# A change to a kernel

A Trainium2 kernel in Tile. Each change is traced through the code before it is run; then its result is given, and at the end why.

## The inputs

From the reference program:

~~~python
D_MODEL = 1024
BATCH = 1
SEQ = 1024
DEPTH = 1
HG_EXPAND = 128
HG_HEADS = D_MODEL // HG_EXPAND
HG_DK = HG_EXPAND
HG_DV = D_MODEL // HG_HEADS
HG_QK = HG_HEADS * HG_DK
HG_WIDTH = HG_HEADS * HG_DV
HG_CHUNK = 64
RET_HEADS = D_MODEL // 256
RET_DK = D_MODEL // RET_HEADS
RET_DV = 2 * RET_DK
RET_QK = RET_HEADS * RET_DK
RET_WIDTH = RET_HEADS * RET_DV
RET_CHUNK = 128
ROPE_BASE = 10000.0
D_FF = 4 * D_MODEL
DEEPNORM_ALPHA = (2 * DEPTH) ** 0.25
DEEPNORM_BETA = (8 * DEPTH) ** -0.25
LN_EPS = 1e-5
HEAD_NORM_EPS = 1e-6
ADA_SCALE = 0.1
IN_SIZES = (HG_QK, HG_QK, HG_WIDTH, HG_WIDTH,
            RET_QK, RET_QK, RET_WIDTH, RET_WIDTH,
            D_MODEL, D_MODEL)
IN_WIDTH = sum(IN_SIZES)
kernel_name = "hgrn2_retention_gated_hybrid_deepnorm_adaln"
_drawn_inputs = setup_inputs
def setup_inputs(seed: int = 0) -> dict:
    key = jax.random.key(seed)
    ks = jax.random.split(key, 20)
    f32 = jnp.float32
    def nrm(k, shape, scale):
        return jax.random.normal(k, shape, f32) * scale
    x = nrm(ks[0], (BATCH, SEQ, D_MODEL), 1.0)
    c = nrm(ks[1], (BATCH, D_MODEL), 1.0)
    positions = jnp.broadcast_to(jnp.arange(SEQ, dtype=jnp.int32), (BATCH, SEQ))
    lb_logits = nrm(ks[2], (DEPTH, HG_QK), 0.5)
    w_ada = nrm(ks[3], (DEPTH, D_MODEL, 6 * D_MODEL), ADA_SCALE * D_MODEL ** -0.5)
    b_ada = nrm(ks[4], (DEPTH, 6 * D_MODEL), 0.01)
    w_in = nrm(ks[5], (DEPTH, D_MODEL, IN_WIDTH), D_MODEL ** -0.5)
    w_pa = nrm(ks[6], (DEPTH, HG_WIDTH, D_MODEL), HG_WIDTH ** -0.5)
    w_pb = nrm(ks[7], (DEPTH, RET_WIDTH, D_MODEL), RET_WIDTH ** -0.5)
    w_o = nrm(ks[8], (DEPTH, D_MODEL, D_MODEL), DEEPNORM_BETA * D_MODEL ** -0.5)
    ln1_g = 1.0 + nrm(ks[9], (DEPTH, D_MODEL), 0.02)
    ln1_b = nrm(ks[10], (DEPTH, D_MODEL), 0.02)
    w_up = nrm(ks[11], (DEPTH, D_MODEL, D_FF), D_MODEL ** -0.5)
    b_up = nrm(ks[12], (DEPTH, D_FF), 0.02)
    w_down = nrm(ks[13], (DEPTH, D_FF, D_MODEL), DEEPNORM_BETA * D_FF ** -0.5)
    b_down = nrm(ks[14], (DEPTH, D_MODEL), 0.02)
    ln2_g = 1.0 + nrm(ks[15], (DEPTH, D_MODEL), 0.02)
    ln2_b = nrm(ks[16], (DEPTH, D_MODEL), 0.02)
    return {"x": x, "c": c, "positions": positions, "lb_logits": lb_logits,
            "w_ada": w_ada, "b_ada": b_ada, "w_in": w_in, "w_pa": w_pa, "w_pb": w_pb,
            "w_o": w_o, "ln1_g": ln1_g, "ln1_b": ln1_b, "w_up": w_up, "b_up": b_up,
            "w_down": w_down, "b_down": b_down, "ln2_g": ln2_g, "ln2_b": ln2_b}
def setup_inputs(seed=0):
    import zlib
    import numpy as np
    out = dict(_drawn_inputs(seed))
    spreads = {}
    factors = {'b_ada': 4.632,
     'ln1_g': 2.721,
     'ln1_b': 2.771,
     'b_up': 4.681,
     'b_down': 18.06,
     'ln2_g': 8.215,
     'ln2_b': 8.181}
    for name, (base, spread) in spreads.items():
        noise = np.random.default_rng([zlib.crc32(name.encode()), seed]).standard_normal(out[name].shape)
        drawn = base * np.exp(spread * noise) if base else spread * noise
        out[name] = __import__('jax').numpy.asarray(drawn.astype(out[name].dtype))
    for name, factor in factors.items():
        out[name] = (out[name] * factor).astype(out[name].dtype)
    return out
~~~

## The kernel

This version passes the check below. Parts that the changes do not touch are left out, as marked.

~~~python
import math
from contextlib import ExitStack
from itertools import chain, islice
import numpy as np
import concourse.bass as bass
import concourse.tile as tile
from concourse import mybir
F32 = mybir.dt.float32
F32R = mybir.dt.float32r
I32 = mybir.dt.int32
U8 = mybir.dt.uint8
AF = mybir.ActivationFunctionType
ALU = mybir.AluOpType
PSUM = bass.MemoryType.PSUM
DRAM = bass.MemoryType.DRAM
P = 128
T = 1024
D = 1024
KT = D // P
HH = 8
RH = 4
DFF = 4 * D
FT = DFF // P
ALPHA = 2.0 ** 0.25
LN_EPS = 1e-5
HEAD_EPS = 1e-6
C_HQ, C_HF, C_HI, C_HG = 0, 1024, 2048, 3072
C_RQ, C_RK, C_RV, C_RG = 4096, 5120, 6144, 8192
C_GA, C_GB = 10240, 11264
B_ADA, B_C, B_G1, B_B1, B_UP, B_LB = 0, 48, 56, 64, 72, 104
N_ROWS = 112
S_SHIFT1, S_SCALE1, S_GATE1, S_SHIFT2, S_SCALE2, S_GATE2 = range(6)
K_ID, K_CAUSAL, K_THETA, K_VSC, K_OSC = 0, 128, 256, 257, 289
N_CONST = 321
DOWN_TAIL = 8
N_LARGE = 14
H_SIZES = (2, 8, 32)
N_MASK = P + 64 + 3 * 384
ADA_WITH = (1, 2)
ADA_AT = (3, 5, 7, 9, 20, 22, 24, 26, 40, 43, 58, 61)
ROT_AT = (13, 17, 21)
N_SMALL = 15
H_SEVEN = (0,)
GB_N, H_LOAD = 5, 5
H_FILL = 63
PB_END, R1_N, R1_AT = 85, 3, 72
ADA_ORDER = [(s, g) for s in (S_GATE2, S_GATE1, S_SCALE2, S_SHIFT2) for g in range(4)]
H_DEFER = ((1, 2), (2, 3))
H_STEPS = 9
def constants():
    c = np.zeros((P, N_CONST), np.float32)
    c[:, K_ID:K_ID + P] = np.eye(P, dtype=np.float32)
    j = np.arange(P)[:, None]
    i = np.arange(P)[None, :]
    c[:, K_CAUSAL:K_CAUSAL + P] = (i >= j).astype(np.float32)
    lin = np.arange(P, dtype=np.float32) * np.float32(1.0 / (P - 1))
    lin[-1] = 1.0
    c[:, K_THETA] = (10000.0 ** (-lin.astype(np.float64))).astype(np.float32)
    lg = np.log1p(-np.exp2(np.float32(-5.0) - np.arange(RH, dtype=np.float32))).astype(np.float32)
    for h in range(RH):
        for n in range(T // P):
            t = n * P + np.arange(P)
            c[:, K_VSC + h * 8 + n] = np.exp(float(lg[h]) * (512 - t)) / 16.0
            c[:, K_OSC + h * 8 + n] = np.exp(float(lg[h]) * (t - 512))
    m = np.zeros((P, N_MASK), np.uint8)
    m[:, :P] = np.eye(P, dtype=np.float32)
    r = np.arange(64)[None, :]
    m[:, P:P + 64] = (j % 2 == 0) & (j // 2 == r)
    for n, s in enumerate(H_SIZES):
        half, quad = j // s % 4, j // (4 * s) == r // (2 * s)
        for i, f in enumerate((r // s % 2 * 2, 1, 0)):
            o = P + 64 + 384 * n + 128 * i
            m[:, o:o + 64] = m[:, o + 64:o + 128] = (half == f) & quad
    return c, m
def weave(a, b, na, nb):
    da = db = False
    ia = ib = 0
    while not (da and db):
        if not da and (db or ia * nb <= ib * na):
            ia += 1
            da = next(a, a) is a
        elif not db:
            ib += 1
            db = next(b, b) is b
def mix(*parts):
    order = sorted((a + (b - a) * (i + 0.5) / n, j) for j, (g, n, a, b) in enumerate(parts) for i in range(n))
    for _, j in order:
        next(parts[j][0], None)
def drain(g):
    for _ in g:
        pass
LINE = 256
class Pool:
    def __init__(self, pool):
        self.pool = pool
    def tile(self, shape, dtype=F32, **kw):
        n, size = math.prod(shape[1:]), 1 if dtype == U8 else 4
        full = -(-n * size // LINE) * LINE // size
        if full == n:
            return self.pool.tile(list(shape), dtype, **kw)
        t = self.pool.tile([shape[0], full], dtype, **kw)[:, :n]
        return t if len(shape) == 2 else t.rearrange("p (a b) -> p a b", a=shape[1])
class Trunk:
# ... lines 104 to 126 left out
    def e2(self, dt=F32):
        return self.xp.tile([P, 512], dt, tag="e", bufs=N_SMALL, name=self.uid("e"))
    def e4(self, dt=F32):
        return self.xp.tile([P, T], dt, tag="fk", bufs=4, name=self.uid("fk"))
# ... lines 131 to 139 left out
    def mm3(self, out, wh, wl, uh, ul, start, stop, more=False):
        mm = self.nc.tensor.matmul
        r = mm(out, wh, uh, start=start, stop=False, skip_group_check=more)
        mm(out, wh, ul, start=False, stop=False, skip_group_check=more)
        return r, mm(out, wl, uh, start=False, stop=stop, skip_group_check=more)
# ... lines 145 to 191 left out
    def specs_R(self, groups, extra):
        V = self.nc.vector
        flat = lambda a: a.rearrange("p (a b) -> p a b", a=4)
        lo, up = slice(0, 512), slice(512, 1024)
# ... lines 196 to 266 left out
    def _split_to(self, n):
        while self.w_split < min(n, len(self.w_tiles)):
# ... lines 269 to 287 left out
            elif place == "R":
                hi, lo = (self.wr.tile([P, 1024], F32R, tag="raw", bufs=4, name=self.uid("wr")) for _ in (0, 1))
            else:
                hi = self.wp.tile([P, 1024], F32R, tag="wh", bufs=3, name=self.uid("wh"))
                lo = self.wp.tile([P, 1024], F32R, tag="wl", bufs=3, name=self.uid("wl"))
# ... lines 293 to 296 left out
    def W(self, key, k=8, ahead=2):
        assert self.w_tiles[self.w_next][1] == key, (self.w_tiles[self.w_next][1], key)
        place = self.w_tiles[self.w_next][2]
        self._split_to(self.w_next + 1 + ahead)
        r = self.w_done.pop(self.w_next)
        self.w_next += 1
        if place in ("raw", "s"):
            return r
        hi, lo = r
        v = (lambda x: x.rearrange("p (k c) -> p k c", k=k))
        return v(hi), v(lo)
    def dense_T(self, wh, wl, half, rhs=None, tag="d"):
        rhs = rhs or self.ublk
        pd = self.ps(tag)
        for k in range(KT):
            uh, ul = rhs(k, half)
            self.mm3(pd, wh[:, k], wl[:, k], uh, ul, k == 0, k == KT - 1)
        return pd
# ... lines 315 to 320 left out
    def combos(self, Bf, tp):
# ... lines 322 to 328 left out
        yield from self.combine("T1", t1)
# ... lines 330 to 336 left out
        yield from self.combine("T2", t2)
        yield from self.combine("T3", t3)
        yield from self.combine("T4", t4)
    def product(self, pd, key, name, cb, first):
        wh, wl = self.W(key + (name,), ahead=4)
        uh, ul = self.cb[cb]
        for k in range(4):
            self.mm3(pd, wh[:, k], wl[:, k], uh[:, k], ul[:, k], first and k == 0, k == 3, more=not first)
    def et(self):
        return self.ev.tile([P, 512], F32, tag="e", bufs=self.e_bufs, name=self.uid("e"))
    def keep(self, src):
        t = self.et()
        self.nc.scalar.activation(t, src, AF.Copy)
        return t
    def seven(self, groups):
# ... lines 352 to 354 left out
        for g, (key, use) in enumerate(groups):
            def put(m, half, bank, kept):
                t = self.et()
                V.tensor_tensor(t, bank, kept, op=ALU.add)
# ... lines 359 to 380 left out
    def seven_rows(self, groups):
        V = self.nc.vector
        def product(banks, key, name, cb, first):
            uh, ul = self.cb[cb]
            for k in range(4):
                while self.w_tiles[self.w_next][1][0] == "ada":
                    self.ada_sum(*self.w_tiles[self.w_next][1][1:])
                wh, wl = (a.rearrange("p a b -> p (a b)") for a in self.W(key + (name, k), ahead=4))
                for tt in range(4):
                    ts = slice(tt * P, tt * P + P)
                    self.mm3(banks[tt], uh[:, k, ts], ul[:, k, ts], wh, wl, first and k == 0, k == 3, more=not first)
        def put(m, half, banks, kept):
            for tt in range(4):
                V.tensor_tensor(kept[tt], kept[tt], banks[tt], op=ALU.add)
                use(m, half, tt, kept[tt], False)
# ... lines 396 to 425 left out
    def use_rows(self, dst, silu):
        def use(m, half, tt, src, bank):
            n = 4 * half + tt
            t = src
            if silu:
                t = self.et()
                self.nc.scalar.activation(t, src, AF.Sigmoid)
                self.nc.vector.tensor_tensor(t, t, src, op=ALU.mult)
            elif bank:
# ... lines 435 to 437 left out
    def consts(self):
# ... lines 439 to 460 left out
        sg = self.small[:, 24:32]
        nc.scalar.activation(sg, c, AF.Sigmoid)
        self.cond = self.small[:, 32:40]
        nc.vector.tensor_tensor(self.cond, c, sg, op=ALU.mult)
# ... lines 465 to 478 left out
    def forget_bound(self):
# ... lines 480 to 484 left out
        self.lb = self.small[:, 56:64]
        nc.vector.tensor_tensor(self.lb, e, e, op=ALU.subtract)
        self.omlb = self.small[:, 64:72]
        nc.vector.tensor_scalar(self.omlb, self.lb, -1.0, 1.0, op0=ALU.mult, op1=ALU.add)
# ... lines 489 to 500 left out
    def start(self):
# ... lines 502 to 512 left out
        for gi, (k0, nk) in enumerate(groups):
# ... lines 514 to 524 left out
            elif gi == 4:
# ... lines 526 to 543 left out
        def turn(k, hf):
# ... lines 545 to 550 left out
            nc.scalar.activation(u, pt, AF.Identity,
                                 scale=self.mod[:, S_SCALE1 * 8 + k:S_SCALE1 * 8 + k + 1],
                                 bias=self.mod[:, S_SHIFT1 * 8 + k:S_SHIFT1 * 8 + k + 1])
            uh, ul = self.ublk(k, hf)
            self.split(uh, ul, u)
        combos = self.combos(Bf, self.wp)
        ada(0)
        turn(0, 0)
        turn(0, 1)
        wt = [self.W(("gb", 0, 0), ahead=0), self.W(("gb", 0, 1), ahead=0), self.W(("gb", 1, 0), ahead=0)]
        banks = [[self.ps("d"), self.ps("d")], [self.ps("d"), self.ps("a")], [self.ps("a"), self.ps("b")]]
        ada(1)
        done = 1
        for k in range(KT):
            if done + 1 < len(groups) and where[k][1] == 0 and where[k][0] + 2 > done:
                done += 1
                ada(done)
            for hf in (0, 1):
                if k + 1 < KT:
                    turn(k + 1, hf)
                if k == KT - 1:
                    break
                for (wh, wl), bk in zip(wt, banks):
                    self.mm3(bk[hf], wh[:, k], wl[:, k], *self.ublk(k, hf), k == 0, False)
            if k >= 4 and k < 7:
                next(combos)
        for j, ((wh, wl), bk) in enumerate(zip(wt, banks)):
            for hf in (0, 1):
                self.mm3(bk[hf], wh[:, k], wl[:, k], *self.ublk(k, hf), False, True)
            if j == 0:
                self._split_to(self.w_next + 1)
        self.forget_bound()
        self.tc.keep_in_program_order(nc.sync.dma_start(self.b12_d, Bf["B12"].rearrange("p k t -> p (k t)")))
        return banks, combos
    def start_end(self, banks, combos):
        nc = self.nc
        nc.gpsimd.dma_start(self.mask8, self.i["k_mask"])
        for m in range(4):
            if m == 3:
                wh, wl = self.W(("gb", 1, 1))
                banks.append([])
            for hf in (0, 1):
                if m == 3:
                    banks[3].append(self.dense_T(wh, wl, hf))
                sg = self.wp.tile([P, 512], F32, tag="gate", bufs=2, name=self.uid("gate"))
                nc.scalar.activation(sg, banks[m][hf], AF.Sigmoid)
                nc.gpsimd.dma_start(self.gb_d[m][:, hf * 512:hf * 512 + 512], sg)
        drain(combos)
    def use_gate(self, dst, silu):
        def use(m, half, src, bank):
            nc = self.nc
            t = self.et()
            nc.scalar.activation(t, src, AF.Sigmoid)
            if silu:
# ... lines 605 to 627 stand in the diff
            nc.gpsimd.dma_start(self.f_d[h][:, sl], f)
            nc.gpsimd.dma_start(self.k_d[h][:, sl], t)
        return use
    def use_turned(self, dst):
        kept = {}
        def use(m, half, src, bank):
            if m == 0:
                kept[half] = src
                return
            V = self.nc.vector
            sl = slice(half * 512, half * 512 + 512)
            pe, po = kept[half], src
            cos, sin = self.cos[:, sl], self.sin[:, sl]
            t = [self.et() for _ in range(3)]
            V.tensor_tensor(t[0], pe, cos, op=ALU.mult)
            V.tensor_tensor(t[1], pe, sin, op=ALU.mult)
            V.tensor_tensor(t[2], po, sin, op=ALU.mult)
            V.tensor_tensor(t[0], t[0], t[2], op=ALU.subtract)
            V.tensor_tensor(pe, po, cos, op=ALU.mult)
            V.tensor_tensor(t[1], t[1], pe, op=ALU.add)
            for e in (0, 1):
                self.nc.gpsimd.dma_start(dst[e * P:(e + 1) * P, sl], t[e])
        return use
    def reload(self):
        t = self.ut(F32)
# ... lines 653 to 662 stand in the diff
                yield from self.h_dense(p)
    def h_load(self, p, hd):
        nc = self.nc
        h = 2 * p + hd
        s = self.hst.setdefault(p, [dict(), dict()])[hd]
        s["q"], s["f"], s["k"] = self.hq[hd], self.e4(), self.e4()
# ... lines 669 to 698 stand in the diff
            s["v"] = v
        c0 = p % 2 * 256
        self.nc.sync.dma_start(v, self.hi_d[p // 2][:, c0:c0 + 256].rearrange("(t p) c -> p t c", p=P))
    def h_levels(self, p, hd):
        nc = self.nc
        h = 2 * p + hd
        s = self.hst[p][hd]
        q, f, k = s["q"], s["f"], s["k"]
        S = [self.hS[(2 * h + hf) % len(self.hS)] for hf in (0, 1)]
        V = nc.vector
        fv = f.rearrange("p (b two) -> p two b", two=2)
        V.tensor_tensor(q[:, 2], q[:, 1], fv[:, 1], op=ALU.mult)
        yield
        for bk in range(4):
            pa = self.ps("a", (P, 384)).rearrange("p (c b w) -> p c b w", c=2, w=3)
            for c in (0, 1):
                n = 2 * bk + c
                nc.tensor.matmul(pa[:, c].rearrange("p b w -> p w b"), k[:, n * P:(n + 1) * P], q[:, :, n * 64:(n + 1) * 64], start=True, stop=True)
            Sv = S[bk // 2][:, bk % 2 * 2:bk % 2 * 2 + 2, :].rearrange("p c (b two) -> p c b two", two=2)
            mk = self.mask8[:, :P].rearrange("p (b two) -> p b two", two=2).unsqueeze(1).to_broadcast([P, 2, 64, 2])
            V.copy_predicated(Sv, mk, pa[:, :, :, 0:2])
            V.copy_predicated(Sv[:, :, :, 1], self.mask8[:, P:P + 64].unsqueeze(1).to_broadcast([P, 2, 64]), pa[:, :, :, 2])
            if bk == 1:
                yield
        X = self.hX
        qp = X[:, 0]
        V.tensor_tensor(qp.rearrange("p (b two) -> p two b", two=2), q[:, 0::2],
                        fv[:, 0].unsqueeze(1).to_broadcast([P, 2, T // 2]), op=ALU.mult)
        ke = k.rearrange("p (b two) -> p two b", two=2)[:, 0]
        V.tensor_tensor(ke, ke, fv[:, 1], op=ALU.mult)
        Dt = self.hD[hd]
        V.tensor_tensor(Dt, fv[:, 0], fv[:, 1], op=ALU.mult)
        for ln, sz in enumerate(H_SIZES):
            B = T // (4 * sz)
            Xv = X.rearrange("p w (b f s) -> p w f b s", f=4, s=sz)
            kv = k.rearrange("p (b f s) -> p f b s", f=4, s=sz)
            Dv = Dt.rearrange("p (b f) -> p f b", f=4)
            D2 = self.xp.tile([P, 2 * B], F32, tag=f"D{2 * ln + 1}", bufs=1, name=self.uid("D"))
            last = sz == H_SIZES[-1]
            D4 = self.xp.tile([P, B], F32, tag=f"D{2 * ln + 2}", bufs=2 if last else 1, name=self.uid("D"))
            by = lambda d, *sh: (d if len(sh) == 2 else d.unsqueeze(1).to_broadcast([P, 2, B])).unsqueeze(len(sh)).to_broadcast([P, *sh])
            V.tensor_tensor(Xv[:, 1, 2], Xv[:, 0, 3], by(Dv[:, 2], B, sz), op=ALU.mult)
            V.tensor_tensor(Xv[:, 1, 1::2], Xv[:, :, 2], by(Dv[:, 1], 2, B, sz), op=ALU.mult)
            D2v = D2.rearrange("p (b two) -> p two b", two=2)
            V.tensor_tensor(D2v, Dv[:, 0::2], Dv[:, 1::2], op=ALU.mult)
            V.tensor_tensor(D4, D2v[:, 0], D2v[:, 1], op=ALU.mult)
            yield
            for bk in range(4):
                pa = self.ps("a", (P, 384))
                for c in (0, 1):
                    n = 2 * bk + c
                    mv = X[:, :, n * P:(n + 1) * P].rearrange("p w (b r) -> p b w r", r=4 * sz)[:, :, :, sz:]
                    nc.tensor.matmul(pa[:, c * 192:(c + 1) * 192].rearrange("p (b w r) -> p b w r", w=2, r=3 * sz),
                                     k[:, n * P:(n + 1) * P], mv, start=True, stop=True)
                pv = pa.rearrange("p (b w r s) -> p b w r s", w=2, r=3, s=sz)
                Sv = S[bk // 2][:, bk % 2 * 2:bk % 2 * 2 + 2, :].rearrange("p c (b f s) -> p (c b) f s", f=4, s=sz)
                if sz == 32 and p == 3:
                    qv = pv.rearrange("p b w r s -> p b (w r) s")
                    for r0, dst, src in ((0, slice(1, 2), slice(0, 1)), (64, slice(3, 4), slice(2, 3)), (32, slice(2, 4), slice(1, 5, 3)),
                                         (0, slice(2, 4), slice(3, 6, 2))):
# ... lines 759 to 762 left out
                for j, (dst, src) in enumerate(((Sv[:, :, 1::2], pv[:, :, 0, 0::2]), (Sv[:, :, 2:4], pv[:, :, :, 1]),
                                                (Sv[:, :, 2:4], pv[:, :, 1, 0::2]))):
                    o = P + 64 + 384 * ln + 128 * j
                    V.copy_predicated(dst, self.mask8[:, o:o + 128].rearrange("p (b two s) -> p b two s", two=2, s=sz), src)
# ... lines 767 to 770 left out
            if last:
                Q = s["Q"] = [self.e2() for _ in (0, 1)]
                for hf in (0, 1):
                    bs = slice(hf * B // 2, hf * B // 2 + B // 2)
# ... lines 775 to 784 left out
    def h_states(self, p, hd):
        nc = self.nc
        h = 2 * p + hd
        s = self.hst[p][hd]
        k, v, Q, S, Dt = s["k"], s["v"], s["Q"], s["S"], s["D"]
        def turned(hf):
            g = self.e2()
            nc.sync.dma_start(g, self.hg_d[h][:, hf * 512:hf * 512 + 512])
            pb = self.ps("b")
            for c in range(4):
                cs = slice(hf * 512 + c * P, hf * 512 + c * P + P)
                nc.tensor.transpose(pb[:, c * P:(c + 1) * P], k[:, cs], self.ident)
            kt = self.e2()
# ... lines 798 to 801 left out
        yield
        for hf in (0, 1):
            g, kt = nxt
            ob, sq = (self.e2().rearrange("p (c e) -> p c e", c=4) for _ in (0, 1))
            ms = self.xp.tile([P, 4], F32, tag="ms", bufs=2, name=self.uid("ms"))
            for c in range(4):
                n = 4 * hf + c
                vn = v[:, n, hd * P:(hd + 1) * P]
                po = self.ps("c", (P, P))
                if n > 0:
                    nc.tensor.matmul(po, Q[hf][:, c * P:(c + 1) * P], state, start=True, stop=False)
                nc.tensor.matmul(po, S[hf][:, c, :], vn, start=n == 0, stop=True)
                nc.scalar.activation(ob[:, c, :], po, AF.Copy)
                nc.scalar.activation(sq[:, c, :], ob[:, c, :], AF.Square, accum_out=ms[:, c:c + 1])
                if n < 7:
                    pu = self.ps("c", (P, P))
                    nc.tensor.matmul(pu, kt[:, c * P:(c + 1) * P], vn, start=True, stop=True)
                    ns = self.xp.tile([P, P], F32, tag="st", bufs=2, name=self.uid("st"))
                    if n == 0:
                        nc.vector.tensor_copy(ns, pu)
                    else:
                        nc.vector.scalar_tensor_tensor(ns, state, Dt[:, n:n + 1], pu, op0=ALU.mult, op1=ALU.add)
                    state = ns
                if n == 2:
                    nxt = turned(1)
                if c == 3:
                    nc.vector.tensor_scalar(ms, ms, 1.0 / P, HEAD_EPS, op0=ALU.mult, op1=ALU.add)
                    rs = self.xp.tile([P, 4], F32, tag="rs", bufs=2, name=self.uid("rs"))
                    nc.gpsimd.tensor_tensor(rs, ms, self.mhalf[:, :4], op=ALU.pow)
                    self.later(H_DEFER[h // 7][0], lambda ob=ob, rs=rs, hf=hf, g=g: self.h_scale(h, hf, ob, rs, g))
                yield
    def h_scale(self, h, hf, ob, rs, g):
        for c in range(4):
            r = self.nc.scalar.activation(ob[:, c, :], ob[:, c, :], AF.Copy, scale=rs[:, c:c + 1])
            if c == 0:
                self.tc.keep_in_program_order(r)
        self.later(H_DEFER[h // 7][1], lambda: self.h_out(h, hf, ob, g))
    def h_out(self, h, hf, ob, g):
        nc = self.nc
        pb = self.ps("b")
        for c in range(4):
            r = nc.tensor.transpose(pb[:, c * P:(c + 1) * P], ob[:, c, :], self.ident)
            if c == 0:
                self.tc.keep_in_program_order(r)
        ot = self.e2()
        nc.vector.tensor_tensor(ot, pb, g, op=ALU.mult)
        nc.gpsimd.dma_start(self.oh_d[h][:, hf * 512:hf * 512 + 512], ot)
    def h_stream(self):
        states = iter(())
        for h in range(HH + 1):
            p, hd = divmod(h, 2)
            levels = self.h_levels(p, hd) if h < HH else iter(())
            if hd == 1 and p < 3:
                self.h_values(p + 1)
# ... lines 856 to 862 stand in the diff
            assert next(levels, None) is None
            if h < HH:
                states = self.h_states(p, hd)
        while self.pend:
            self.tick()
            yield
    def gate_proj(self, what, dst, ms):
        nc = self.nc
        for m in ms:
            wh, wl = self.W((what, m // 2, m % 2))
            for hf in (0, 1):
                pd = self.dense_T(wh, wl, hf)
                sg = self.e2()
                nc.scalar.activation(sg, pd, AF.Sigmoid)
                nc.gpsimd.dma_start(dst[m][:, hf * 512:hf * 512 + 512], sg)
                yield
    def h_merge(self):
        nc = self.nc
        o = []
        for e in range(KT):
            t = self.wr.tile([P, 1024], F32, tag="raw", bufs=4, name=self.uid("ohr"))
            nc.sync.dma_start(t, self.oh_d[e])
            o.append(self.ut(k=2))
            self.split(o[e][:, 0], o[e][:, 1], t)
        yield
        rhs = lambda k, half: (o[k][:, 0, half * 512:half * 512 + 512], o[k][:, 1, half * 512:half * 512 + 512])
        for m in range(KT):
            wh, wl = self.W(("pa", m // 2, m % 2))
            for hf in (0, 1):
                sl = slice(hf * 512, hf * 512 + 512)
                sg = self.e2()
                nc.sync.dma_start(sg, self.ga_d[m][:, sl])
                pd = self.dense_T(wh, wl, hf, rhs)
                nc.vector.tensor_tensor(sg, pd, sg, op=ALU.mult)
                nc.gpsimd.dma_start(self.y1_d[m][:, sl], sg)
                yield
    def rotary(self):
        nc = self.nc
        V = nc.vector
        MAG = 12582912.0
        TWO_PI = 2.0 * math.pi
        def parts(v, bits):
            out = []
            for b in bits:
                if b is None:
                    out.append(float(np.float32(v)))
                    break
                q = 2.0 ** (math.floor(math.log2(abs(v))) + 1 - b)
                h = math.floor(v / q) * q
                out.append(h)
                v -= h
            return out
        p2 = parts(TWO_PI, (9, 9, 11, None))
        c16 = math.remainder(65536.0, TWO_PI)
        q16 = parts(abs(c16), (8, 8, None))
        sgn = 1.0 if c16 > 0 else -1.0
        W = 256
# ... lines 920 to 924 left out
        for s in range(T // W):
            cs = slice(s * W, (s + 1) * W)
            pi = self.rp.tile([P, W], I32, tag="rot_i", bufs=1, name=self.uid("rot"))
            nc.sync.dma_start(pi, self.i["positions"][0:1, cs].to_broadcast([P, W]))
            a, m, y, n = (self.rp.tile([P, W], F32, tag="rot_" + c, bufs=1, name=self.uid("rot")) for c in "amyn")
# ... lines 930 to 943 left out
            nc.scalar.activation(y, a, AF.Sin, scale=0.5)
# ... lines 945 to 947 left out
    def r_qk(self, h):
# ... lines 949 to 952 left out
        for hf in (0, 1):
            sl = slice(hf * 512, hf * 512 + 512)
            q, k = ([self.e2() for _ in (0, 1)] for _ in (0, 1))
            for t, d in ((q, self.rq_d), (k, self.rk_d)):
                for e in (0, 1):
                    nc.sync.dma_start(t[e], d[h][e * P:(e + 1) * P, sl])
# ... lines 959 to 975 left out
    def r_scores(self, h, q, k):
# ... lines 977 to 979 left out
        for c in range(4):
            cs = slice(c * P, (c + 1) * P)
# ... lines 982 to 986 left out
        sf = self.e2().rearrange("p (c i) -> p c i", c=4)
        nc.vector.tensor_tensor(sf, pa.rearrange("p (c i) -> p c i", c=4),
                                self.cst[:, K_CAUSAL:K_CAUSAL + P].unsqueeze(1).to_broadcast([P, 4, P]), op=ALU.mult)
        sh, sl = (self.e2(F32R).rearrange("p (c i) -> p c i", c=4) for _ in (0, 1))
        self.split(sh, sl, sf)
        self.rst[h].setdefault("s", []).append((sh, sl))
# ... lines 993 to 995 left out
    def r_v(self, h, n):
        nc = self.nc
        hi, lo = self.e2(F32R), self.e2(F32R)
# ... lines 999 to 1001 left out
        nc.scalar.activation(hi, t, AF.Copy, scale=sc)
        nc.vector.scalar_tensor_tensor(lo, t, sc, hi.bitcast(F32), op0=ALU.mult, op1=ALU.subtract)
        return hi, lo
    def r_head(self, h, banks="ccb"):
# ... lines 1006 to 1015 left out
        for n in range(8):
            g = self.e2()
# ... lines 1018 to 1022 left out
            cs = slice(c * P, (c + 1) * P)
            ns = None
            if n < 7:
                kh, kl = st["kn"][n // 2]
                ns = []
                for e in (0, 1):
                    es = slice(e * P, (e + 1) * P)
                    for i, (l, r) in enumerate(((kh, vh), (kl, vh), (kh, vl))):
                        mm(G[e], l[:, n % 2, es], r, start=n == 0 and i == 0, stop=i == 2, skip_group_check=n > 0)
                    gg = self.e4(F32R)
# ... lines 1033 to 1036 left out
            sh, sl = st["s"][hf]
            pairs = [(sh[:, c, :], vh), (sl[:, c, :], vh), (sh[:, c, :], vl)]
# ... lines 1039 to 1046 left out
            nc.scalar.activation(of[n], po, AF.Copy, scale=self.cst[:, K_OSC + h * 8 + n:K_OSC + h * 8 + n + 1])
# ... lines 1048 to 1050 left out
    def r_heads(self):
        for h in range(2, RH):
            yield from self.r_head(h)
# ... lines 1054 to 1056 left out
    def r_fill(self):
        yield from self.h_merge()
        self.os = [self.r_merge_in(1, e) for e in range(4)]
    def r_norm(self, h, n, of, g):
# ... lines 1061 to 1068 left out
        nc.scalar.activation(of, of, AF.Copy, scale=rs)
        self.later(3, lambda: self.r_out(h, n, of))
    def r_out(self, h, n, of):
# ... lines 1072 to 1075 left out
        ot = self.e2().rearrange("p (e t) -> p e t", e=4)
        nc.scalar.activation(ot, pb.rearrange("p (e t) -> p e t", e=4), AF.Copy)
        nc.gpsimd.dma_start(self.or_d[h].rearrange("(e p) t -> p e t", p=P)[:, :, n * P:(n + 1) * P], ot)
    def ada_sum(self, sec, g):
        raws = self.W(("ada", sec, g), ahead=4)
        acc = self.e2()[:, :256] if self.ap is None else self.ap.tile([P, 256], F32, tag="adacc", bufs=4, name=self.uid("acc"))
# ... lines 1082 to 1084 left out
    def ada_sums(self):
        pr = None
        for n, (acc, sec, g) in enumerate(self.acc):
            if n % 2 == 0:
                pr = self.ps("a")
            pn = pr[:, n % 2 * 256:n % 2 * 256 + 256]
# ... lines 1091 to 1095 left out
    def ada_row(self, acc, sec, g, pr):
        nc = self.nc
        nc.tensor.matmul(pr, self.ones, acc, start=True, stop=True)
        br = (self.et() if self.ap else self.e2())[:1, :256]
        nc.sync.dma_start(br, self.i["b_ada"][0:1, sec * D + 256 * g:sec * D + 256 * g + 256])
        nc.vector.scalar_tensor_tensor(br, pr, 1.0, br, op0=ALU.add, op1=ALU.add)
# ... lines 1102 to 1108 left out
    def r_merge_acc(self, h, mp, os, halves, key, ahead):
        nc, V = self.nc, self.nc.vector
        wh, wl = self.W(key, k=4, ahead=ahead)
        for j in (0, 1):
            m = 2 * mp + j
            ms = slice(j * P, (j + 1) * P)
            for hf in halves:
                sl = slice(hf * 512, hf * 512 + 512)
                if h == RH - 1:
                    gb = self.e2()
                    nc.sync.dma_start(gb, self.gb_d[m][:, sl])
                    y1 = self.e2()
                    nc.sync.dma_start(y1, self.y1_d[m][:, sl])
                pd = self.ps("d")
                for e in range(4):
                    self.mm3(pd, wh[:, e, ms], wl[:, e, ms], os[e][0][:, sl], os[e][1][:, sl], e == 0, e == 3)
                if h == 0:
                    t = self.e2()
                    nc.scalar.activation(t, pd, AF.Copy)
# ... lines 1128 to 1131 left out
                V.tensor_tensor(ya, ya, pd, op=ALU.add)
# ... lines 1133 to 1135 left out
    def r_first(self):
        os = [self.r_merge_in(0, e) for e in range(4)]
        for mp in range(4):
            yield from self.r_merge_acc(0, mp, os, (0, 1), ("pb", 0, mp, 0), 2)
# ... lines 1140 to 1150 left out
    def out_proj(self):
# ... lines 1152 to 1161 left out
        def coefs():
            AB = op.tile([P, 16], F32, name="u2AB")
            A, B = AB[:, 0:8], AB[:, 8:16]
# ... lines 1165 to 1170 left out
            for j in range(2):
                js = slice(j * 512, j * 512 + 512)
# ... lines 1173 to 1179 left out
        def y_parts(t):
            yh = self.wp.tile([P, 8, P], F32R, tag="wh", bufs=3, name=self.uid("yh"))
            yl = self.wp.tile([P, 8, P], F32R, tag="wl", bufs=3, name=self.uid("yl"))
            for q in (0, 1):
                ks = slice(4 * q, 4 * q + 4)
# ... lines 1185 to 1187 left out
        for t in range(8):
# ... lines 1189 to 1194 left out
            for ch in (0, 1):
                cs = slice(ch * 512, ch * 512 + 512)
# ... lines 1197 to 1205 left out
            nc.scalar.activation(z, z, AF.Identity, scale=rs, bias=nm)
# ... lines 1207 to 1216 left out
    def out_second(self, t, z, A, B, RA, RB):
        nc, V = self.nc, self.nc.vector
        hf, tl = t // 4, t % 4
        ts = slice(tl * P, (tl + 1) * P)
# ... lines 1221 to 1223 left out
        for q in (0, 1):
# ... lines 1225 to 1227 left out
            for k in range(4):
                kk = 4 * q + k
                nc.scalar.activation(self.u2f[f"B{q + 1}{hf + 1}"][:, k, ts], pt[:, k * P:(k + 1) * P], AF.Identity,
                                     scale=A[:, kk:kk + 1], bias=B[:, kk:kk + 1])
# ... lines 1232 to 1237 left out
        elif t > 3:
            next(self.u2, None)
    def second_parts(self, hf):
        for q in (0, 1):
            b = f"B{q + 1}{hf + 1}"
            yield from self.combine(b, self.u2f[b])
    def keep_h(self, j, name, t):
        self.nc.gpsimd.dma_start(self.h_d[j][name], t)
    def use_square(self, j, tile, last):
        V = self.nc.vector
        h = {}
        def use(m, half, src, bank):
# ... lines 1250 to 1252 left out
            nc.scalar.activation(t, src, AF.Relu, bias=self.cols[:, B_UP + i:B_UP + i + 1])
# ... lines 1254 to 1262 left out
            elif name == "L22":
# ... lines 1264 to 1276 left out
    def up_plain(self):
        wt = [self.W(("up", 0, t)) for t in (0, 1)]
        use = self.use_square(0, self.rt, (1, 1))
        for half in (0, 1):
            for m in (0, 1):
                use(m, half, self.dense_T(*wt[m], half), True)
    def down_seven(self):
# ... lines 1284 to 1300 left out
        def prepare(n):
# ... lines 1302 to 1305 left out
            if p == 0 and s < 4:
                raws[j] = self.W(("dn", s, j))
# ... lines 1308 to 1311 left out
            elif right == "R11":
                src = r[0][:, 0]
            elif right == "T1":
                src = self.t1 = tmp()
                V.tensor_tensor(src, r[0][:, 512:], r[0][:, :512], op=ALU.subtract)
            elif right == "T2":
                src = T2[j]
                V.tensor_tensor(src, r[1], self.t1, op=ALU.subtract)
            elif right == "R22":
                src = r[0][:, 512:]
                V.tensor_tensor(T2[j], r[0][:, :512], T2[j], op=ALU.subtract)
            elif right == "T3":
# ... lines 1324 to 1331 left out
        def multiply(n, tts, last):
# ... lines 1333 to 1335 left out
            for tt in tts:
                ts = slice(tt * P, tt * P + P)
# ... lines 1338 to 1341 left out
        lo, up = slice(0, 512), slice(512, 1024)
# ... lines 1343 to 1350 left out
        def second_part(t):
            mv, rs = self.norm_stats(stats[:, t])
            for cs in (lo, up):
                z = rows[t][:, cs]
                V.scalar_tensor_tensor(z, z, mv[:, 0:1], consts["lg"][:, cs], op0=ALU.subtract, op1=ALU.mult)
                V.scalar_tensor_tensor(z, z, rs, consts["lb"][:, cs], op0=ALU.mult, op1=ALU.add)
# ... lines 1357 to 1367 left out
        for n, (s, j, p) in enumerate(seq):
            if n + AHEAD < len(seq):
                prepare(n + AHEAD)
            if n == 4:
                for name, ap in (("g2", self.g_d[S_GATE2]), ("lg", i["ln2_g"]), ("lb", i["ln2_b"])):
# ... lines 1373 to 1382 left out
                continue
            multiply(n, range(4), j == J - 1)
            if j < J - 1:
                continue
            for tt in range(4):
                X, Y = banks["X"][tt], banks["Y"][tt]
                if (s, p) == (0, 0):
                    keep(Y, tt, lo)
                elif (s, p) == (0, 1):
                    add(X, tt, lo)
                    later.append(lambda tt=tt: first_part(tt, lo))
                elif (s, p) == (1, 0):
                    keep(Y, 4 + tt, up)
                elif (s, p) == (1, 1):
                    keep(X, tt, up)
                elif s == 2:
                    add(X, 4 + tt, up)
                    later.append(lambda tt=tt: first_part(4 + tt, up))
                elif s == 3:
                    add(Y, tt, up)
                    later.append(lambda tt=tt: first_part(tt, up))
            if s == 3:
                later += [lambda tt=tt: second_part(tt) for tt in range(4)]
def build(ctx, tc, ins, out):
    k = Trunk(ctx, tc, ins, out)
    k.pool("edge", "right").pool.tile([P, 24], F32, name="edge")
    k.up = k.pool("u", "left")
    k.cp = k.pool("const", "left")
    k.wr = k.pool("raw", "left")
    k.psum = k.pool("psum", space=PSUM)
    k.dp = k.pool("dram", space=DRAM)
    dt = lambda name, n, rows=P: [k.dp.tile([rows, T], F32, name=f"{name}{j}") for j in range(n)]
    k.oh_d, k.hg_d = dt("oh_d", HH), dt("hg_d", HH)
    k.v_d, k.rg_d = ([k.dp.tile([T, 512], F32, name=f"{c}_d{h}") for h in range(RH)] for c in ("v", "rg"))
    k.hi_d = [k.dp.tile([T, 512], F32, name=f"hi_d{h}") for h in (0, 1)]
    k.or_d = dt("or_d", RH, 512)
    k.q_d, k.f_d, k.k_d = dt("q_d", HH), dt("f_d", HH), dt("k_d", HH)
    k.rq_d, k.rk_d = dt("rq_d", RH, 256), dt("rk_d", RH, 256)
    k.ga_d, k.gb_d, k.y1_d = dt("ga_d", KT), dt("gb_d", KT), dt("y1_d", KT)
    k.h_d = [{c: k.dp.tile([P, 512], F32, name=f"h_d{j}{c}") for c in ("L11", "L12", "L22", "S1", "S2", "S3", "S4")}
             for j in range(FT // 2)]
    k.yb_d = [[k.dp.tile([P, 2048], F32, name=f"yb_d{a}{b}") for b in (0, 1)] for a in (0, 1)]
    k.b12_d = k.dp.tile([P, 2048], F32, name="b12_d")
    k.z2_d = [k.dp.tile([P, D], F32, name=f"z2_d{t}") for t in range(8)]
    k.g_d = {s: k.dp.tile([1, D], F32, name=f"g_d{s}") for s in (S_GATE1, S_GATE2)}
    w_in = ins["w_in"]
    light = []
    for j in range(4):
        light.append((("hg", j), C_HG + 256 * j, k.use_gate(lambda m, j=j: k.hg_d[2 * j + m], True)))
        light.append((("ga", j), C_GA + 256 * j, k.use_gate(lambda m, j=j: k.ga_d[2 * j + m], False)))
    kept = light[:3]
    del light[:3]
    for h in range(RH):
        kept.append((("rq", h), C_RQ + 256 * h, k.use_turned(k.rq_d[h])))
        if h < RH - 1:
# ... lines 1438 to 1444 stand in the diff
    for p in (p for p in range(4) if p not in H_SEVEN):
        plain.append(k.in_turn(*(k.spec_T(w_in, 0, c0 + 256 * p, (c, p)) for c, c0 in (("hq", C_HQ), ("hf", C_HF)))))
    ada = []
    for s, g in ADA_ORDER:
        c0 = s * D + 256 * g
        pcs = [ins["w_ada"][512 * i:512 * i + 512, c0:c0 + 256].rearrange("(k p) c -> p k c", p=P) for i in (0, 1)]
        ada.append((pcs, [(("ada", s, g), "raw", None)]))
    for h in range(RH):
        if h == 1:
            for m in range(4):
                plain.append(k.spec_T(ins["w_pa"], 0, 256 * m, ("pa", m)))
        for hv in (0, 1) if h == RH - 1 else (0,):
            for mp in range(4):
                w = ins["w_pb"][512 * h:512 * h + 512, 256 * mp:256 * mp + 256].rearrange("(k p) c -> p k c", p=P)
                plain.append(k.spec_1(w, ("pb", h, mp, hv)))
                if h in ADA_WITH and mp % 2 == 1:
                    plain.append(ada.pop())
                if h == RH - 1:
                    kk = 4 * hv + mp
                    plain.append(k.spec_1(ins["w_o"][kk * P:(kk + 1) * P, :], ("wo", kk), "R" if kk == 6 else "w" if kk == 7 else "U"))
    plain.append(k.spec_T(ins["w_up"], 0, 0, ("up", 0)))
    ups = [(("up", j), k.use_square(j, k.rt, (1, 0))) for j in range(1, 16)]
    rest = k.specs_S([(ins["w_up"], 256 * key[1], key, False) for key, _ in ups])
    wd = ins["w_down"]
    two = lambda j, cs: wd[256 * j:256 * j + 256, cs].rearrange("(k p) c -> p k c", p=P)
    lo, up = slice(0, 512), slice(512, 1024)
    for st in range(4):
        for j in range(FT // 2):
            pcs = {0: [two(j, lo)],
                   1: [wd[256 * j:256 * j + P, :], wd[256 * j + P:256 * j + 256, up]],
                   2: [two(j, up)],
                   3: [wd[256 * j + P:256 * j + 256, :]]}[st]
            rest.append((pcs, [(("dn", st, j), "raw", None)]))
    rows = [(("hi", 0), k.use_rows(k.hi_d, False))]
    rows += [(("rv", g), k.use_rows(k.v_d[2 * g:2 * g + 2], False)) for g in (0, 1)]
    rows += [(("rg", g), k.use_rows(k.rg_d[2 * g:2 * g + 2], True)) for g in (0, 1)]
    sevens = k.specs_R([(w_in, {"hi": C_HI, "rv": C_RV, "rg": C_RG}[key[0]] + 1024 * key[1], key) for key, _ in rows],
                       [(ADA_AT[j], spec) for j, spec in enumerate(ada)])
    sevens += k.specs_S([(w_in, c0, key, key[0] in ("rq", "rk")) for key, c0, _ in kept])
    k.build_stream([first, sevens, plain, rest], {("gb", 2, 0): 1})
    with ExitStack() as sb:
        with ExitStack() as sx:
            k.wp = k.pool("w0", "left", sx)
            with ExitStack() as s:
                k.st = k.pool("start", "right", s)
                begun = k.start()
            k.sp = k.pool("s", "right", sb)
            k.w_phase = 1
            k.start_end(*begun)
        with ExitStack() as se:
            k.ev = k.pool("ev", "left", se)
            k.e_bufs = 12
            k.rp = k.pool("rot", "left", se)
            k.cos = k.rp.tile([P, T], F32, name="cos")
# ... lines 1499 to 1505 left out
            weave(k.seven([(key, use) for key, _, use in kept]), turns, 12, 2)
    k.hst, k.rst = {}, {}
# ... lines 1508 to 1510 left out
    with ExitStack() as s:
# ... lines 1512 to 1522 left out
        hq = [k.up.tile([P, 2048], F32, tag="U", bufs=N_LARGE, name=f"hq{j}") for j in (0, 1)]
        k.hq = [t[:, :1536].rearrange("p (w b) -> p w b", w=3) for t in hq]
        k.hD = [t[:, 1536:] for t in hq]
        k.hv = [k.ut(F32, 8) for _ in (0, 1)]
        for hd in (0, 1):
            k.h_load(0, hd)
            if hd == 0:
# ... lines 1530 to 1534 left out
        nf, n = 8 * (4 - len(H_SEVEN)), 9 * H_STEPS
        mix((rec, n - 4, 4, n), (k.h_fill(), nf, 4, H_FILL), (pb, 16, H_FILL, PB_END), (r1, R1_N, R1_AT, n))
# ... lines 1537 to 1544 left out
        for h in range(1, RH):
            os, k.os = k.os, []
            for hv in ((0,), (1,)) if h == RH - 1 else ((0, 1),):
                for mp in range(4):
# ... lines 1549 to 1555 left out
                    if h == RH - 1:
                        k.wo.append(k.W(("wo", 4 * hv[0] + mp), k=1, ahead=0 if final else 2))
# ... lines 1558 to 1587 left out
def kernel(**inputs):
    import concourse.bacc as bacc
    from concourse.bass_utils import run_bass_kernel_spmd
# ... lines 1591 to 1610 left out
~~~

## The check

Each version is built for the chip and then run in the instruction-level simulator with its race detector on. The run must end, and the outputs must be finite and agree with the reference within bounds. A version can fail by a data race, a semaphore race, a deadlock, NaN or inf, wrong values, a read of memory that it has not written, or a refusal by the build. The simulator fills memory that was never written with NaN and refuses most reads of bytes that still belong to an earlier tile. Tile gives a tile its slot at its first write; tiles of one tag take their slots in the order in which the code first writes them, while other ready work may be reordered; a deadlock over slots is found when the kernel is built.

## Change 1, to the kernel above

~~~diff
--- before.py
+++ after.py
@@ -605,23 +605,23 @@
                 nc.vector.tensor_tensor(t, t, src, op=ALU.mult)
             nc.gpsimd.dma_start(dst(m)[:, half * 512:half * 512 + 512], t)
         return use
-    def use_query(self, p):
+    def use_query(self, p, tile):
         def use(m, half, src, bank):
             nc = self.nc
             h = 2 * p + m
-            sg, t = self.et(), self.et()
+            sg, t = tile(), tile()
             nc.scalar.activation(sg, src, AF.Sigmoid)
             pr, sr = (a.rearrange("p (b two) -> p two b", two=2) for a in (src, sg))
             tv = t.rearrange("p (two b) -> p two b", two=2)
             nc.vector.scalar_tensor_tensor(tv, pr, self.omlb[:, h:h + 1], sr, op0=ALU.mult, op1=ALU.mult)
             nc.gpsimd.dma_start(self.q_d[h].rearrange("p (w b) -> p w b", w=2)[:, :, half * 256:half * 256 + 256], tv)
         return use
-    def use_forget(self, p):
+    def use_forget(self, p, tile):
         def use(m, half, src, bank):
             nc = self.nc
             h = 2 * p + m
             sl = slice(half * 512, half * 512 + 512)
-            f, t = self.et(), self.et()
+            f, t = tile(), tile()
             nc.scalar.activation(f, src, AF.Sigmoid)
             nc.scalar.activation(t, src, AF.Sigmoid, scale=-1.0)
             nc.scalar.activation(f, f, AF.Identity, scale=self.omlb[:, h:h + 1], bias=self.lb[:, h:h + 1])
@@ -653,10 +653,13 @@
         self.nc.sync.dma_start(t.rearrange("p k t -> p (k t)"), self.b12_d)
         yield from self.combine("B12", t)
     def h_dense(self, p):
-        self.hst.setdefault(p, [dict(), dict()])
+        uses = {"hq": self.use_query(p, self.e2), "hf": self.use_forget(p, self.e2)}
         for hd in (0, 1):
             for what in ("hq", "hf"):
-                yield from self.h_cols(p, what, hd)
+                wh, wl = self.W((what, p, hd))
+                for hf in (0, 1):
+                    uses[what](hd, hf, self.dense_T(wh, wl, hf), True)
+                    yield
     def h_fill(self):
         for p in range(4):
             if p not in H_SEVEN:
@@ -669,30 +672,6 @@
         nc.sync.dma_start(s["q"][:, 0:2], self.q_d[h].rearrange("p (w b) -> p w b", w=2))
         nc.sync.dma_start(s["f"], self.f_d[h])
         nc.sync.dma_start(s["k"], self.k_d[h])
-    def h_cols(self, p, what, hd):
-        nc = self.nc
-        h = 2 * p + hd
-        s = self.hst[p][hd]
-        wh, wl = self.W((what, p, hd))
-        if what == "hq":
-            s["q"] = self.hq[hd]
-        elif what == "hf":
-            s["f"], s["k"] = self.e4(), self.e4()
-        for hf in (0, 1):
-            sl = slice(hf * 512, hf * 512 + 512)
-            pd = self.dense_T(wh, wl, hf)
-            if what == "hf":
-                nc.scalar.activation(s["f"][:, sl], pd, AF.Sigmoid)
-                nc.scalar.activation(s["k"][:, sl], pd, AF.Sigmoid, scale=-1.0)
-                nc.scalar.activation(s["f"][:, sl], s["f"][:, sl], AF.Identity,
-                                     scale=self.omlb[:, h:h + 1], bias=self.lb[:, h:h + 1])
-            else:
-                sg = self.e2()
-                nc.scalar.activation(sg, pd, AF.Sigmoid)
-                pr, sr = (a.rearrange("p (b two) -> p two b", two=2) for a in (pd, sg))
-                nc.vector.scalar_tensor_tensor(s["q"][:, 0:2, hf * 256:hf * 256 + 256], pr, self.omlb[:, h:h + 1], sr,
-                                               op0=ALU.mult, op1=ALU.mult)
-            yield
     def h_values(self, p):
         v = self.hv[p % 2]
         for s in self.hst.setdefault(p, [dict(), dict()]):
@@ -856,7 +835,7 @@
             for n in range(H_STEPS):
                 next(states, None)
                 next(levels, None)
-                if n == H_LOAD and h > 0 and (h + 1) // 2 in H_SEVEN:
+                if n == H_LOAD and 0 < h < HH - 1:
                     self.h_load((h + 1) // 2, (h + 1) % 2)
                 self.tick()
                 yield
@@ -1438,7 +1417,7 @@
             kept.append(light.pop(0))
         kept.append((("rk", h), C_RK + 256 * h, k.use_turned(k.rk_d[h])))
     for p in H_SEVEN:
-        kept += [(("hq", p), C_HQ + 256 * p, k.use_query(p)), (("hf", p), C_HF + 256 * p, k.use_forget(p))]
+        kept += [(("hq", p), C_HQ + 256 * p, k.use_query(p, k.et)), (("hf", p), C_HF + 256 * p, k.use_forget(p, k.et))]
     kept += light
     first = [k.spec_T(w_in, 0, C_GB + 256 * m, ("gb", m)) for m in (0, 1)]
     plain = [k.spec_T(w_in, 0, C_GB + 256 * m, ("gb", m), ("U" if m == 2 else "w", "w")) for m in (2, 3)]
~~~

### Trace

1. The diff, hunk by hunk.
 - `use_query(self, p, tile)` and `use_forget(self, p, tile)`: scratch tiles come from a passed allocator. They write DRAM `q_d[h]`, `f_d[h]`, `k_d[h]`.
 - `h_dense`: for p = 1..3 each dense product (PSUM tag "d") goes to those uses with `self.e2` (tag "e", 15 slots) instead of straight into `s["q"]` or `s["f"]` and `s["k"]`, and the `setdefault` goes.
 - `h_cols` removed: direct writes of `s["q"]`, and of `s["f"]` and `s["k"]` (these two of tag "fk", 4 slots).
 - `h_stream`: `if n == H_LOAD and 0 < h < HH - 1:` now loads heads 2..7.
 - `build`: the seven path passes `k.et`.

2. Seven path. `k.use_query(p, k.et)` gives the same `et` allocator as before for p = 0, in a phase where `k.ev` is open. Nothing changes there.

3. Operands of the new dense path. `src` is a [128, 512] PSUM bank. `nc.scalar.activation(sg, src, AF.Sigmoid)` reads it on ScalarE, and `scalar_tensor_tensor(tv, pr, omlb, sr)` has one tensor input in PSUM and one in SBUF, which stays within the rule, stated by the Trainium skill's PSUM page, of at most one PSUM tensor input on VectorE. The DMAs read SBUF tiles `tv`, `f`, `t`. Legal.

4. Layout. `use_query` writes `q_d[h]` viewed as (w b), w = 2, columns `half*256`, from `tv` of [128, 2, 256]. `h_load` reads the same view into `s["q"][:, 0:2]`, with b = 512. `f` and `k` use columns `half*512`. The layouts agree with the removed direct writes.

5. Names. Does `self.hst[p]` exist without the removed `setdefault`? `h_load` does `self.hst.setdefault(p, ...)`, as does `h_values`. `s["q"] = self.hq[hd]` is set in `h_load` before `h_levels` of that head first runs. Closed.

6. "fk" slots. At h = 1, n = 5 the load takes two tiles for head 2. Head 1 holds two. Head 0's `k` is last read by `turned(1)`, issued inside `h_states` at c = 2 of the first half, the fourth `next`, which is n = 3. That precedes n = 5 in code order, so head 0's pair can be released: 2 + 2 = 4. A middle trip, h = 4, is alike. `r_head` also uses `e4`, but the load for head 7 comes at step 59, before `R1_AT` = 72. No slot cycle appears.

7. The `hq` overwrite. Head h+1 loads `hq[(h+1) % 2]`, last read by the levels of head h-1, which ended in the previous iteration. Tile tracks that write after read. "e" slots: a unit takes two, released after its DMAs; nothing holds a tile while awaiting another of its own kind. Closed.

8. The new requirement: each `h_load` of heads 2..7 reads DRAM that `h_dense` must already have written in code order. Formerly the fill only had to finish before `h_levels` of that head began. Is it early enough now? The interleave is `mix((rec, n - 4, 4, n), (k.h_fill(), nf, 4, H_FILL), ...)` with n = 9·9 = 81 and nf = 8·3 = 24.
 - `rec` has 77 trips over 4..81, trip i at 4.5 + i.
 - Fill has 24 trips over 4..63, spacing 59/24 = 2.4583, trip i at 4 + 2.4583(i + 0.5).
 - `h_dense` yields 8 times per p, as before (2 heads × 2 kinds × 2 halves). The order per head is hq half 0, hq half 1, hf half 0, hf half 1.

9. Where `rec` stands when `mix` begins is in left-out lines. The printed `n - 4` trips on the range 4..n fit four steps already taken out of 81, so that step s runs at s + 0.5. `H_FILL = 63` = 7·9 also fits: it is the step at which head 7's levels begin, the old deadline. Were `rec` fresh, every step would be 4 later; that reading is kept for step 11.

10. Run under that clock. The load of head h+1 is at step 9h + 5; the last hf half of that head is its fourth unit.
 - h = 1: load of head 2 at 14.5; unit 3 at 12.60. Written first.
 - h = 2: head 3 at 23.5; unit 7 at 22.44. Written first.
 - h = 3: head 4 at 32.5; unit 11 at 32.27. Written first, by 0.23.
 - h = 4: head 5 at 41.5; unit 14 at 39.65, unit 15 at 42.10. Unit 15 comes after the load.
 - h = 5: head 6 at 50.5; unit 18 at 49.48, unit 19 at 51.94. After the load.
 - h = 6: head 7 at 59.5; unit 22 at 59.31, unit 23 at 61.77. After the load.
 So `nc.sync.dma_start(s["f"], self.f_d[h])` for h = 5 reads all 1024 columns while only 0..511 have been written, and `k_d[5]` likewise. Columns 512..1023 of these DRAM tiles have no earlier writer: each `f_d[j]` is allocated once by `dt("f_d", HH)`, and heads 4..7 never go through the seven path, since `H_SEVEN = (0,)`.

11. Could scheduling repair it? Tile takes dependencies from the order of accesses. The load precedes unit 15's store, so the store is made to wait on the load; the load waits on nothing that fills those columns. No cycle results, only a read of unwritten bytes, whose fill is NaN. With a fresh `rec` instead, the loads fall at 45.5, 54.5 and 63.5, after 42.10, 51.94 and 61.77, and the fault would vanish. The printed `n - 4` and `H_FILL` speak against that reading.

12. The remaining load condition: `h < HH - 1` stops at h = 6, so no head 8 is loaded, and head 1 is loaded before the stream. The bounds are right.

13. Weighing. Shapes, operands and slots hold. The ordering between fill and load fails from head 5 on, in code order rather than by timing, provided the stream is four steps ahead. The first thing met would be the DMA of `f_d[5]` reading a half that nothing has written; NaN further on would be its consequence. The forecast is a read of never-written memory.

Verdict before the run: it reads memory that it has not written, or goes out of bounds (chance of passing: 20 in 100).

### Result

The version produced NaN or inf.

~~~text
NonfiniteError: f_d5_116 has 65536 nan elements, 50%
~~~

## Trying a fix

Steps 8 to 11 already found this fault. The message's `f_d5_116` is the forget tile of head 5, and 65536 elements, 50%, are its 128 by 512 upper columns, due from unit 15 at 42.10, after the load at 41.5. A repair must place all loads after their fourth units; `H_LOAD` alone does so.

~~~diff
--- before.py
+++ after.py
@@ -42,5 +42,5 @@
 N_SMALL = 15
 H_SEVEN = (0,)
-GB_N, H_LOAD = 5, 5
+GB_N, H_LOAD = 5, 8
 H_FILL = 63
 PB_END, R1_N, R1_AT = 85, 3, 72
~~~

The loads of heads 5, 6 and 7 move to 44.5, 53.5 and 62.5, after the units at 42.10, 51.94 and 61.77; the smallest margin is 0.73. Each load still precedes the next head's levels, and the "fk" pairs it replaces are finished. The remaining risk is a slot cycle on tag "e", now taken twice per unit, which a read of unwritten memory could have hidden. Chance of passing: 84 in 100.

The patched version passed the check.

The pass confirms that moving every load to n = 8 cures the fault; the version was not run on a chip. The margins still rest on left-out lines for the four-step lead. It gives up three steps of prefetch lead: each load now sits just before its head's levels. Ending the fill's range sooner is another place. The forecast's "could have hidden" is false: slot deadlocks show at the build, which the failing version had passed.

## Why change 1 failed

The deciding rule is code order: a load written before its store waits on nothing that fills the bytes. The order comes from the code, the NaN fill from the stated check.

Before the change, `h_cols` wrote `s["f"]` and `s["k"]` in SBUF directly, so unit 23 only had to precede head 7's levels at 63.5.

A chip would be harmed too: the program itself loads before it stores, so head 5 would use stale DRAM (not run).

The trace in hindsight. The forecast was right about the cause, which step 10 decided.

Step 7 is false where it says "nothing holds a tile while awaiting another of its own kind". In `use_query`, `sg` is written before `t` first gets its slot, both of tag "e"; `use_forget` does the same with `f` and `t`. The patched version keeps these lines and passes, so no deadlock followed.

Step 13's "NaN further on" is not refuted: the message stops at the DRAM tile itself. Only the class forecast, a read of unwritten memory, differs from the class reported, NaN or inf.

Step 9 inferred the four steps already taken from the printed `n - 4` and `H_FILL`, since the lines that take them are left out. The failure supports it: with a fresh `rec` the load of head 5 would fall at 45.5, after its last unit. Heads 6 and 7 as later faults were not shown by a run.

To carry over. When a value handed over in SBUF becomes a store to DRAM and a later load, check that every store is written before its load in the interleaved code order; the deadline moves from first use to the load, so recompute the interleave for each head.
